# A change to a kernel

A Trainium2 kernel in Tile. Each change is traced through the code before it is run; then its result is given, and at the end why.

## The inputs

From the reference program:

~~~python
D_MODEL = 1024
BATCH = 1
SEQ = 512
DEPTH = 2
GRID_W = 64
CTX_LEN = 256
HEAD_DIM = 64
N_HEADS = D_MODEL // HEAD_DIM
HEADS_A = N_HEADS // 2
HEADS_B = N_HEADS - HEADS_A
GQA_GROUP = 4
KV_A = HEADS_A // GQA_GROUP
KV_B = HEADS_B // GQA_GROUP
WINDOW = 128
Q_BLOCK = 128
HEADS_C = D_MODEL // (2 * HEAD_DIM)
FFN_HIDDEN = ((8 * D_MODEL // 3 + 255) // 256) * 256
ROPE_THETA = 10000.0
EPS = 1e-6
NEG_INF = -1e30
N_EVEN = (DEPTH + 1) // 2
N_ODD = DEPTH // 2
EVEN_IN = (HEADS_A + 2 * KV_A + HEADS_B + 2 * KV_B) * HEAD_DIM
EVEN_OUT = (HEADS_A + HEADS_B) * HEAD_DIM
ODD_IN = 3 * 2 * HEADS_C * HEAD_DIM
ODD_OUT = HEADS_C * 2 * HEAD_DIM
kernel_name = "hybrid_dit_window_axial_diff_prefix"
_drawn_inputs = setup_inputs
def setup_inputs(seed: int = 0) -> dict:
    key = jax.random.key(seed)
    ks = jax.random.split(key, 26)
    f32 = jnp.float32
    def nrm(k, shape, s):
        return jax.random.normal(k, shape, f32) * s
    def gain(k, shape):
        return 1.0 + 0.02 * jax.random.normal(k, shape, f32)
    D, F, d = D_MODEL, FFN_HIDDEN, HEAD_DIM
    return {
        "x": nrm(ks[0], (BATCH, SEQ, D), 1.0),
        "c": nrm(ks[1], (BATCH, D), 1.0),
        "ctx": nrm(ks[2], (BATCH, CTX_LEN, D), 1.0),
        "c_ctx": nrm(ks[3], (D,), 1.0),
        "mod_w": nrm(ks[4], (DEPTH, D, 6 * D), 0.5 * D ** -0.5),
        "mod_b": nrm(ks[5], (DEPTH, 6 * D), 0.02),
        "norm_mix_w": gain(ks[6], (DEPTH, D)),
        "norm_ffn_w": gain(ks[7], (DEPTH, D)),
        "ev_w_in": nrm(ks[8], (N_EVEN, D, EVEN_IN), D ** -0.5),
        "ev_w_out": nrm(ks[9], (N_EVEN, EVEN_OUT, D), EVEN_OUT ** -0.5),
        "ev_qn_a": gain(ks[10], (N_EVEN, d)),
        "ev_kn_a": gain(ks[11], (N_EVEN, d)),
        "ev_qn_b": gain(ks[12], (N_EVEN, d)),
        "ev_kn_b": gain(ks[13], (N_EVEN, d)),
        "ev_sink_a": nrm(ks[14], (N_EVEN, HEADS_A), 0.5),
        "od_w_in": nrm(ks[15], (N_ODD, D, ODD_IN), D ** -0.5),
        "od_w_out": nrm(ks[16], (N_ODD, ODD_OUT, D), ODD_OUT ** -0.5),
        "od_qn": gain(ks[17], (N_ODD, d)),
        "od_kn": gain(ks[18], (N_ODD, d)),
        "od_lq1": nrm(ks[19], (N_ODD, d), 0.1),
        "od_lk1": nrm(ks[20], (N_ODD, d), 0.1),
        "od_lq2": nrm(ks[21], (N_ODD, d), 0.1),
        "od_lk2": nrm(ks[22], (N_ODD, d), 0.1),
        "od_subln": gain(ks[23], (N_ODD, 2 * d)),
        "ffn_w_in": nrm(ks[24], (DEPTH, D, 2 * F), D ** -0.5),
        "ffn_w_out": nrm(ks[25], (DEPTH, F, D), F ** -0.5),
    }
def setup_inputs(seed=0):
    import zlib
    import numpy as np
    out = dict(_drawn_inputs(seed))
    spreads = {}
    factors = {'norm_mix_w': 8.0,
     'norm_ffn_w': 6.625,
     'ev_qn_a': 8.0,
     'ev_kn_a': 8.0,
     'ev_qn_b': 8.0,
     'ev_kn_b': 8.0,
     'ev_sink_a': 8.0,
     'od_qn': 8.0,
     'od_kn': 8.0,
     'od_lq1': 8.0,
     'od_lk1': 8.0,
     'od_lq2': 37.516,
     'od_lk2': 8.0,
     'od_subln': 197.35}
    for name, (base, spread) in spreads.items():
        noise = np.random.default_rng([zlib.crc32(name.encode()), seed]).standard_normal(out[name].shape)
        drawn = base * np.exp(spread * noise) if base else spread * noise
        out[name] = __import__('jax').numpy.asarray(drawn.astype(out[name].dtype))
    for name, factor in factors.items():
        out[name] = (out[name] * factor).astype(out[name].dtype)
    return out
~~~

## The kernel

This version passes the check below.

~~~python
import math
from contextlib import ExitStack
import numpy as np
import concourse.bass as bass
import concourse.tile as tile
from concourse import mybir
from concourse._compat import with_exitstack
F32 = mybir.dt.float32
F32R = mybir.dt.float32r
BF16 = mybir.dt.bfloat16
AF = mybir.ActivationFunctionType
ALU = mybir.AluOpType
AX = mybir.AxisListType
AP = bass.AP
P = 128
D = 1024
KT = D // P
SEQ = 512
CTX = 256
NT = (SEQ + CTX) // P
NTX = SEQ // P
TOK = SEQ + CTX
HD = 64
FFN = 2816
NF = FFN // P
EPS = 1e-6
NEG = -1e30
GRID_W = 64
THETA = 10000.0
CTX_FIRST = (4, 5, 0, 1, 2, 3)
WB0, WB1 = 5, 5
MODS = (0, 0, 0, 2)
LAM_INIT = 0.8 - 0.6 * math.exp(-0.3)
C_ID, C_S2, C_MK, C_ONE = 0, 128, 130, 386
C_N = C_ONE + 128
def swap_pairs(ap):
    dims = [list(d) for d in ap.ap]
    step, n = dims[-1]
    return AP(ap.tensor, ap.offset + step, dims[:-1] + [[2 * step, n // 2], [-step, 2]])
def bc(ap, pos, n):
    dims = [list(d) for d in ap.ap]
    return AP(ap.tensor, ap.offset, dims[:pos] + [[0, n]] + dims[pos:])
def dram_rows(ap, n=P):
    return AP(ap.tensor, ap.offset, [[0, n]] + [list(d) for d in ap.ap])
@with_exitstack
def backbone(es: ExitStack, tc: tile.TileContext, x, c, ctx, c_ctx, mod_w, mod_b, norm_mix_w, norm_ffn_w,
             ev_w_in, ev_w_out, ev_qn_a, ev_kn_a, ev_qn_b, ev_kn_b, ev_sink_a,
             od_w_in, od_w_out, od_qn, od_kn, od_lq1, od_lk1, od_lq2, od_lk2, od_subln,
             ffn_w_in, ffn_w_out, consts, rope, out):
    nc = tc.nc
    PSUM = bass.MemoryType.PSUM
    cp = es.enter_context(tc.tile_pool(name="cp", bufs=1))
    keep = es.enter_context(tc.tile_pool(name="keep", bufs=1))
    small = es.enter_context(tc.tile_pool(name="small", bufs=6))
    p_sc = es.enter_context(tc.tile_pool(name="p_sc", bufs=2, space=PSUM))
    p_1 = es.enter_context(tc.tile_pool(name="p_1", bufs=1, space=PSUM))
    turn = {"acc": 0, "tr": 0}
    def phase_pool(name, side="left"):
        return tc.tile_pool(name=name, bufs=1, side=side, reuse_waits="tile")
    class Pool:
        def __init__(self, name, side="left"):
            self.cm = phase_pool(name, side)
            self.pool = self.cm.__enter__()
        def close(self):
            self.cm.__exit__(None, None, None)
    def raw_tile(shape, name):
        return keep.tile(shape, F32, name=name, tag="raw", bufs=2)
    def acc_tile(name, n=512, one=None):
        if one is None:
            one = turn["acc"] = 1 - turn["acc"]
        return p_1.tile([P, 512], F32, name=name, tag=f"acc{one}")[:, :n]
    def tr_tile(name, shape, dt=F32, one=None):
        if one is None:
            one = turn["tr"] = 1 - turn["tr"]
        return p_1.tile(shape, dt, name=name, tag=f"tr{one}")
    def f32(ap):
        return ap.bitcast(F32)
    cst = cp.tile([P, C_N], F32, name="cst")
    nc.sync.dma_start(cst, consts)
    rows = cp.tile([48, P], F32, name="rows")
    nc.scalar.dma_start(rows[0:8, :], c.rearrange("o (k p) -> (o k) p", p=P))
    nc.scalar.dma_start(rows[8:16, :], c_ctx.rearrange("(k p) -> k p", p=P))
    nc.scalar.dma_start(rows[16:32, :], norm_mix_w.rearrange("l (k p) -> (l k) p", p=P))
    nc.scalar.dma_start(rows[32:48, :], norm_ffn_w.rearrange("l (k p) -> (l k) p", p=P))
    brows = cp.tile([96, P], F32, name="brows")
    nc.scalar.dma_start(brows, mod_b.rearrange("l (k p) -> (l k) p", p=P))
    ident = cst[:, C_ID:C_ID + P]
    identr = cp.tile([P, P], F32R, name="identr")
    nc.scalar.copy(identr, ident)
    identb = cp.tile([P, P], BF16, name="identb")
    nc.scalar.copy(identb, ident)
    maskb = cp.tile([P, 2, P], BF16, name="maskb")
    nc.scalar.copy(maskb.rearrange("p a b -> p (a b)"), cst[:, C_MK:C_MK + 2 * P])
    neghalf = cp.tile([P, 8], F32, name="neghalf")
    nc.gpsimd.memset(neghalf, -0.5)
    nc.scalar.activation(rows[0:16, :], rows[0:16, :], AF.Silu)
    pcol = tr_tile("pcol", [P, 48])
    nc.tensor.transpose(pcol, rows, ident[0:48, 0:48])
    cols = cp.tile([P, 48], F32, name="cols")
    nc.vector.tensor_copy(cols, pcol)
    pb = tr_tile("pb", [P, 96])
    nc.tensor.transpose(pb, brows, ident[0:96, 0:96])
    bcol = cp.tile([P, 2, 6, KT], F32, name="bcol")
    nc.vector.tensor_copy(bcol.rearrange("p l j k -> p (l j k)"), pb)
    s_pad = cp.tile([P, KT, 32], F32, name="s_pad")
    nc.gpsimd.memset(s_pad, 0.0)
    nc.vector.tensor_copy(s_pad[:, :, 0:2], cols[:, 0:16].rearrange("p (i k) -> p k i", i=2))
    sel2 = cst[:, C_S2:C_S2 + 2]
    def rsqrt(ss, n, inv, tag):
        r = small.tile([P, n], F32, name="rs_" + tag, tag="rs_" + tag)
        nc.gpsimd.tensor_scalar(r, ss, inv, EPS, ALU.mult, ALU.add)
        nc.gpsimd.tensor_tensor(r, r, neghalf[:, :n], ALU.pow)
        return r
    modc = [cp.tile([P, 6, KT, 2], F32, name=f"modc{l}") for l in range(2)]
    aff = [cp.tile([P, 2, KT, 2], F32, name=f"aff{l}") for l in range(2)]
    def mod_chunk(l, part, n, width, pieces, new_tile, pool, bank, wide=None):
        c0 = part * D + n * width
        ps = p_1.tile([P, width], F32, name="mod", tag=bank) if wide is None else \
            wide.tile([P, 1024], F32, name="mod", tag="sc")[:, :width]
        kp = KT // pieces
        for pc in range(pieces):
            w = new_tile([P, kp, width], "modw")
            nc.sync.dma_start(
                w, mod_w[l, pc * kp * P:(pc + 1) * kp * P, c0:c0 + width].rearrange("(j p) n -> p j n", p=P))
            for a in range(kp):
                k = pc * kp + a
                j = k % 4
                nc.tensor.matmul(ps[32 * j:32 * j + 32, :], s_pad[:, k, :], w[:, a, :],
                                 start=k < 4, stop=k >= 4, tile_position=(0, 32 * j))
        r = pool.tile([P, width], F32, name="modr", tag="modr", bufs=2)
        nc.scalar.copy(r, ps)
        nb = width // P
        k0, k1 = n * nb, (n + 1) * nb
        pc2 = p_1.tile([P, nb, 2], F32, name="modcol", tag=bank)
        for b in range(nb):
            nc.tensor.matmul(pc2[:, b, :], r[:, b * P:(b + 1) * P], sel2, start=True, stop=True)
        nc.vector.tensor_tensor(modc[l][:, part, k0:k1, :], pc2, bc(bcol[:, l, part, k0:k1], 2, 2), ALU.add)
        if part in (1, 4):
            f = 0 if part == 1 else 1
            w0 = 16 + 16 * f + 8 * l
            nc.vector.scalar_tensor_tensor(aff[l][:, f, k0:k1], modc[l][:, part, k0:k1], 1.0,
                                           bc(cols[:, w0 + k0:w0 + k1], 2, 2), ALU.add, ALU.mult)
    def gate_rows(l, part, pool, n):
        res = []
        for i in range(n):
            g = pool.tile([P, D], F32, name=f"g{i}", tag=f"g{i}")
            for h in range(2):
                ps = acc_tile("gps")
                for k in range(4):
                    col = modc[l][:, part, 4 * h + k, i:i + 1]
                    nc.tensor.matmul(ps[:, k * P:(k + 1) * P], col.to_broadcast([P, P]), ident,
                                     start=True, stop=True)
                nc.scalar.copy(g[:, h * 512:(h + 1) * 512], ps)
            res.append(g)
        return res
    hT = [keep.tile([P, KT, TOK], F32R, name="hThi", tag="hThi"),
          keep.tile([P, KT, TOK], F32R, name="hTlo", tag="hTlo")]
    def norm_hT(t, xt, l, f, pool):
        i = 0 if t < NTX else 1
        h = pool.tile([P, D], F32, name="nh", tag="nh", bufs=1)
        ss = small.tile([P, 1], F32, name="nss", tag="nss")
        nc.scalar.activation(h, xt, AF.Square, accum_out=ss)
        r = rsqrt(ss, 1, 1.0 / D, "n")
        nc.scalar.activation(h, xt, AF.Copy, scale=r)
        hc = pool.tile([P, KT, P], F32, name="nhc", tag="nhc", bufs=1)
        for g in range(2):
            pt = tr_tile("npt", [P, 4, P], one=1)
            for k in range(4):
                nc.tensor.transpose(pt[:, k, :], h[:, (4 * g + k) * P:(4 * g + k + 1) * P], ident)
            for k in range(4):
                kk = 4 * g + k
                nc.vector.tensor_scalar(hc[:, kk, :], pt[:, k, :], aff[l][:, f, kk, i:i + 1],
                                        modc[l][:, 3 * f, kk, i:i + 1], ALU.mult, ALU.add)
        hi = hT[0][:, :, t * P:(t + 1) * P]
        nc.scalar.copy(hi, hc)
        nc.vector.tensor_sub(hT[1][:, :, t * P:(t + 1) * P], hc, f32(hi))
    def unit(pool, views, shape, bufs, name, sub=None):
        raw = raw_tile(shape, name + "r")
        for dst, src in views(raw):
            nc.sync.dma_start(dst, src)
        hi = pool.tile(shape, F32R, name=name + "h", tag="whi", bufs=bufs)
        lo = pool.tile(shape, F32R, name=name + "l", tag="wlo", bufs=bufs)
        nc.scalar.copy(hi, raw)
        (sub or nc.vector).tensor_sub(lo, raw, f32(hi))
        return hi, lo
    def load_x(t):
        xt = keep.tile([P, D], F32, name=f"x{t}", tag="xo", bufs=6)
        src = x[0, t * P:(t + 1) * P, :] if t < NTX else ctx[0, (t - NTX) * P:(t - NTX + 1) * P, :]
        nc.sync.dma_start(xt, src)
        return xt
    def rope_tables(pool, wq, wk):
        rp = raw_tile([P, NTX, 2, HD], "rp")
        nc.sync.dma_start(rp, rope)
        w = pool.tile([P, 2, HD], F32, name="rw", tag="rw")
        nc.sync.dma_start(w[:, 0, :], dram_rows(wq))
        nc.sync.dma_start(w[:, 1, :], dram_rows(wk))
        nc.vector.tensor_scalar(w[:, 0, :], w[:, 0, :], HD ** -0.5, None, ALU.mult)
        tb = pool.tile([P, 2, NTX, 2, HD], F32, name="rt", tag="rt")
        for j in range(2):
            nc.vector.tensor_tensor(tb[:, j, :, 0, :], rp[:, :, 0, :], bc(w[:, j, :], 1, NTX), ALU.mult)
            sw = swap_pairs(w[:, j, :])
            nc.vector.tensor_tensor(tb[:, j, :, 1, :].rearrange("p t (a b) -> p t a b", b=2),
                                    rp[:, :, 1, :].rearrange("p t (a b) -> p t a b", b=2),
                                    bc(sw, 1, NTX), ALU.mult)
        return w, tb
    def qk_norm_rope(ps, nq, nk, t, w, tb, pool):
        n = nq + nk
        sq = pool.tile([P, n * HD], F32, name="sq", tag="qz", bufs=2)
        nc.scalar.activation(sq, ps[:, :n * HD], AF.Square)
        ss = small.tile([P, n], F32, name="qss", tag="qss")
        nc.vector.tensor_reduce(ss, sq.rearrange("p (h d) -> p h d", d=HD), AX.X, ALU.add)
        r = rsqrt(ss, n, 1.0 / HD, "q")
        y = pool.tile([P, n, HD], F32, name="qy", tag="qy", bufs=2)
        nc.vector.tensor_tensor(y, ps[:, :n * HD].rearrange("p (h d) -> p h d", d=HD), bc(r, 2, HD), ALU.mult)
        parts = [(0, 0, nq), (1, nq, nk)]
        parts = [p for p in parts if p[2]]
        if t >= NTX:
            for j, h0, m in parts:
                nc.vector.tensor_tensor(y[:, h0:h0 + m], y[:, h0:h0 + m], bc(w[:, j, :], 1, m), ALU.mult)
            return y
        z = pool.tile([P, n, HD], F32, name="qz", tag="qz", bufs=2)
        for j, h0, m in parts:
            sn = tb[:, j, t, 1, :].rearrange("p (a b) -> p a b", b=2)
            ys = y[:, h0:h0 + m].rearrange("p h d -> p (h d)")
            for hh in range(1):
                nc.vector.tensor_tensor(
                    z[:, h0:h0 + m].rearrange("p h (a b) -> p h a b", b=2),
                    swap_pairs(y[:, h0:h0 + m]), bc(sn, 1, m), ALU.mult)
            nc.vector.tensor_tensor(y[:, h0:h0 + m], y[:, h0:h0 + m], bc(tb[:, j, t, 0, :], 1, m), ALU.mult)
        nc.vector.tensor_add(y, y, z)
        return y
    def project(ps, t, ws, c0, c1):
        hs = [hT[j][:, :, t * P:(t + 1) * P] for j in range(2)]
        for k in range(KT):
            whi, wlo = ws[k // 2]
            a, b = whi[:, k % 2, c0:c1], wlo[:, k % 2, c0:c1]
            nc.tensor.matmul(ps, hs[0][:, k, :], a, start=k == 0, stop=False)
            nc.tensor.matmul(ps, hs[0][:, k, :], b, start=False, stop=False)
            nc.tensor.matmul(ps, hs[1][:, k, :], a, start=False, stop=k == KT - 1)
    def residual(xt, ps, g, n, pool):
        tmp = pool.tile([P, 512], F32, name="rtmp", tag="rtmp", bufs=2)
        nc.vector.tensor_mul(tmp, ps, g[:, n * 512:(n + 1) * 512])
        nc.vector.tensor_add(xt[:, n * 512:(n + 1) * 512], xt[:, n * 512:(n + 1) * 512], tmp)
    def split(pool, src, shape, tag, bufs):
        hi = pool.tile(shape, F32R, name=tag + "h", tag=tag + "h", bufs=bufs)
        lo = pool.tile(shape, F32R, name=tag + "l", tag=tag + "l", bufs=bufs)
        nc.scalar.copy(hi, src)
        nc.vector.tensor_sub(lo, src, f32(hi))
        return hi, lo
    def transposed_probs(Pt, heads, tiles, pool):
        res = []
        per = 4 // heads
        for g0 in range(0, len(tiles), per):
            grp = tiles[g0:g0 + per]
            m = len(grp)
            pt = tr_tile("ppt", [P, per, heads, P])
            for a, kc in enumerate(grp):
                for hh in range(heads):
                    nc.tensor.transpose(pt[:, a, hh, :], Pt[:, hh, kc * P:(kc + 1) * P], ident)
            hi, lo = split(pool, pt[:, :m], [P, m, heads, P], "PT", 2)
            for a in range(m):
                res.append((hi[:, a], lo[:, a]))
        return res
    def in_proj0(b, tabs, wp, st, qp):
        qc, kc, vc = ((b * 256, 512 + 64 * b, 640 + 64 * b) if b < 2 else
                      (768 + (b - 2) * 256, 1280 + 64 * (b - 2), 1408 + 64 * (b - 2)))
        if b % 2 == 0:
            tabs[b // 2] = rope_tables(wp, *((ev_qn_a[0], ev_kn_a[0]) if b < 2 else (ev_qn_b[0], ev_kn_b[0])))
        w, tb = tabs[b // 2]
        ws = []
        for u in range(4):
            def views(raw, u=u):
                for c0, c1, s in ((0, 256, qc), (256, 320, kc), (320, 384, vc)):
                    yield raw[:, :, c0:c1], ev_w_in[0, u * 256:(u + 1) * 256, s:s + c1 - c0].rearrange(
                        "(j p) n -> p j n", p=P)
            ws.append(unit(wp, views, [P, 2, 384], WB0, "wi", nc.gpsimd if b else nc.vector))
        kT = st.tile([P, 2, TOK], F32R, name="kT", tag="kT", bufs=2)
        vv = st.tile([P, NT, 2, HD], F32R, name="vv", tag="vv", bufs=2)
        qs = {}
        late = None
        yield qs, kT, vv
        for t in CTX_FIRST:
            ps = acc_tile("inps", 384, one=0)
            project(ps, t, ws, 0, 384)
            raw = wp.tile([P, 384], F32, name="qkv", tag="qkv", bufs=2)
            nc.scalar.copy(raw, ps)
            nc.scalar.copy(vv[:, t, 0, :], raw[:, 320:384])
            nc.gpsimd.tensor_sub(vv[:, t, 1, :], raw[:, 320:384], f32(vv[:, t, 0, :]))
            y = qk_norm_rope(raw, 4, 1, t, w, tb, wp)
            qd = wp.tile([P, 4, 2, HD], F32R, name="qd", tag="qd", bufs=2)
            nc.scalar.copy(qd[:, :, 0, :], y[:, 0:4])
            nc.vector.tensor_sub(qd[:, :, 1, :], y[:, 0:4], f32(qd[:, :, 0, :]))
            kd = wp.tile([P, 2, 2, HD], F32R, name="kd", tag="kd", bufs=2)
            kb = bc(y[:, 4, :], 1, 2)
            nc.scalar.copy(kd[:, 0], kb)
            nc.gpsimd.tensor_sub(kd[:, 1], kb, f32(kd[:, 0]))
            if late:
                late()
            def late(t=t, qd=qd, kd=kd):
                pt = tr_tile("qpt", [P, 4, P], F32R)
                for h in range(4):
                    nc.tensor.transpose(pt[:, h, :], qd[:, h].rearrange("p a d -> p (a d)"), identr)
                qt = qp.tile([P, 4, P], F32R, name="qt", tag="qt", bufs=4 if qp is wp else 6)
                nc.scalar.copy(qt, f32(pt))
                qs[t] = qt
                pk = tr_tile("kpt", [P, 2, P], F32R)
                for j in range(2):
                    nc.tensor.transpose(pk[:, j, :], kd[:, j].rearrange("p a d -> p (a d)"), identr)
                nc.scalar.copy(kT[:, :, t * P:(t + 1) * P], f32(pk))
            if t == CTX_FIRST[-1]:
                late()
            yield
    def attend0(b, t, state, o_t, sink, negsink, mp):
        qs, kT, vv = state
        isA = b < 2
        if t >= NTX:
            xt0, nx = 0, 0
        elif isA:
            xt0 = max(t - 1, 0)
            nx = min(t + 2, NTX) - xt0
        else:
            xt0, nx = 0, NTX
        n = CTX + nx * P
        vt = [4, 5] + list(range(xt0, xt0 + nx))
        for hp in range(2):
            Pt = mp.tile([P, 2, TOK], F32, name="Pt", tag="Pt", bufs=2)
            nm = small.tile([P, 2], F32, name="nm", tag="nm")
            sm = small.tile([P, 2], F32, name="sm", tag="sm")
            hs = 4 * b + 2 * hp
            for hh in range(2):
                sc = p_sc.tile([P, 1024], F32, name="sc", tag="sc")
                q = qs[t][:, 2 * hp + hh, :]
                nc.tensor.matmul(sc[:, 256:512], q, kT[:, 0, SEQ:TOK], start=True, stop=False)
                nc.tensor.matmul(sc[:, 256:512], q, kT[:, 1, SEQ:TOK], start=False, stop=True)
                if nx:
                    k0, k1 = xt0 * P, (xt0 + nx) * P
                    masks = []
                    if isA and t > 0:
                        masks.append((t - 1 - xt0, 0))
                    if isA and t < NTX - 1:
                        masks.append((t + 1 - xt0, 1))
                    so = sc[:, 512:512 + nx * P]
                    nc.tensor.matmul(so, q, kT[:, 0, k0:k1], start=True, stop=False)
                    nc.tensor.matmul(so, q, kT[:, 1, k0:k1], start=False, stop=not masks)
                    for a, (kk, mk) in enumerate(masks):
                        nc.tensor.matmul(so[:, kk * P:(kk + 1) * P], identb, maskb[:, mk, :],
                                         start=False, stop=a == len(masks) - 1)
                s = sc[:, 256:256 + n]
                c1 = slice(hh, hh + 1)
                if isA:
                    mx = small.tile([P, 1], F32, name="mx", tag="mx")
                    nc.vector.tensor_reduce(mx, s, AX.X, ALU.max)
                    nc.vector.scalar_tensor_tensor(nm[:, c1], mx, -1.0, negsink[:, hs + hh:hs + hh + 1],
                                                   ALU.mult, ALU.min)
                else:
                    nc.vector.tensor_reduce(nm[:, c1], s, AX.X, ALU.max, negate=True)
                nc.scalar.activation(Pt[:, hh, :n], s, AF.Exp, bias=nm[:, c1], accum_out=sm[:, c1])
            if isA:
                es_ = small.tile([P, 2], F32, name="es", tag="es")
                nc.gpsimd.tensor_add(es_, nm, sink[:, hs:hs + 2])
                nc.scalar.activation(es_, es_, AF.Exp)
            if isA:
                nc.vector.tensor_add(sm, sm, es_)
            rc = small.tile([P, 2], F32, name="rc", tag="rc")
            nc.vector.reciprocal(rc, sm)
            nc.scalar.activation(Pt[:, 0, :n], Pt[:, 0, :n], AF.Copy, scale=rc[:, 0:1])
            nc.vector.tensor_scalar(Pt[:, 1, :n], Pt[:, 1, :n], rc[:, 1:2], None, ALU.mult)
            PT = transposed_probs(Pt, 2, list(range(n // P)), mp)
            av = acc_tile("av", 256, one=1)
            for a, (hi, lo) in enumerate(PT):
                v = vv[:, vt[a]].rearrange("p a d -> p (a d)")
                nc.tensor.matmul(av, v, hi.rearrange("p h q -> p (h q)"), start=a == 0, stop=False)
                nc.tensor.matmul(av, v, lo.rearrange("p h q -> p (h q)"), start=False, stop=a == len(PT) - 1)
            kt = 2 * b + hp
            tmp = mp.tile([P, P], F32, name="otmp", tag="otmp", bufs=2)
            nc.scalar.copy(tmp[0:64, :], av[64:128, 0:P])
            nc.scalar.copy(tmp[64:128, :], av[0:64, P:2 * P])
            nc.vector.tensor_add(o_t[t][0:64, kt, :], av[0:64, 0:P], tmp[0:64, :])
            nc.vector.tensor_add(o_t[t][64:128, kt, :], av[64:128, P:2 * P], tmp[64:128, :])
    def neg_lambda(mp):
        lqk = mp.tile([HD, 4], F32, name="lqk")
        for j, a in enumerate((od_lq1, od_lk1, od_lq2, od_lk2)):
            nc.sync.dma_start(lqk[:, j:j + 1], a.rearrange("o d -> d o"))
        lpr = mp.tile([HD, 2], F32, name="lpr")
        l3 = lqk.rearrange("p (a b) -> p a b", b=2)
        nc.vector.tensor_tensor(lpr, l3[:, :, 0], l3[:, :, 1], ALU.mult)
        lps = acc_tile("lps", 2, one=1)
        nc.tensor.matmul(lps, cst[0:HD, C_ONE:C_ONE + P], lpr, start=True, stop=True)
        lex = mp.tile([P, 2], F32, name="lex")
        nc.scalar.activation(lex, lps, AF.Exp)
        nlam = mp.tile([P, 1], F32, name="nlam")
        nc.vector.tensor_tensor(nlam, lex[:, 1:2], lex[:, 0:1], ALU.subtract)
        nc.vector.tensor_scalar(nlam, nlam, -LAM_INIT, None, ALU.add)
        return nlam
    def in_proj1(h, tabs, wp, st):
        w, tb = tabs
        ws = []
        for u in range(4):
            def views(raw, u=u):
                for j in range(3):
                    yield raw[:, :, j * P:(j + 1) * P], od_w_in[
                        0, u * 256:(u + 1) * 256, j * D + h * P:j * D + (h + 1) * P].rearrange(
                        "(j p) n -> p j n", p=P)
            ws.append(unit(wp, views, [P, 2, 384], WB1, "wi", nc.gpsimd if h else nc.vector))
        kT = st.tile([P, 2, TOK], F32R, name="kT", tag="kT")
        vv = st.tile([P, NT, 2, P], F32R, name="vv", tag="vv")
        qs = {}
        late = None
        yield qs, kT, vv
        for t in CTX_FIRST:
            nq = 2 if t < NTX else 0
            n = 384 if nq else 256
            ps = acc_tile("inps", n, one=0)
            project(ps, t, ws, 384 - n, 384)
            raw = wp.tile([P, 384], F32, name="qkv", tag="qkv", bufs=2)
            nc.scalar.copy(raw[:, :n], ps)
            v = raw[:, n - P:n]
            nc.scalar.copy(vv[:, t, 0, :], v)
            nc.gpsimd.tensor_sub(vv[:, t, 1, :], v, f32(vv[:, t, 0, :]))
            y = qk_norm_rope(raw, nq, 2, t, w, tb, wp)
            if nq:
                qd = wp.tile([P, 2, 2, 2, HD], F32R, name="qd", tag="qd", bufs=2)
                yb = bc(y[:, 0:2], 2, 2)
                nc.scalar.copy(qd[:, 0], yb)
                nc.vector.tensor_sub(qd[:, 1], yb, f32(qd[:, 0]))
            kd = wp.tile([P, 2, 2, HD], F32R, name="kd", tag="kd", bufs=2)
            nc.scalar.copy(kd[:, :, 0, :], y[:, nq:nq + 2])
            nc.gpsimd.tensor_sub(kd[:, :, 1, :], y[:, nq:nq + 2], f32(kd[:, :, 0, :]))
            if late:
                late()
            def late(t=t, nq=nq, qd=qd if nq else None, kd=kd):
                if nq:
                    pt = tr_tile("qpt", [P, 2, 2, P], F32R)
                    for j in range(2):
                        for a in range(2):
                            nc.tensor.transpose(pt[:, j, a, :], qd[:, j, a].rearrange("p a d -> p (a d)"), identr)
                    qt = st.tile([P, 2, 2, P], F32R, name="qt", tag="qt", bufs=4)
                    nc.scalar.copy(qt, f32(pt))
                    qs[t] = qt
                pk = tr_tile("kpt", [P, 2, P], F32R)
                for a in range(2):
                    nc.tensor.transpose(pk[:, a, :], kd[:, a].rearrange("p a d -> p (a d)"), identr)
                nc.scalar.copy(kT[:, :, t * P:(t + 1) * P], f32(pk))
            if t == CTX_FIRST[-1]:
                late()
            yield
    def attend1(h, t, state, o_t, nlam, subln, mp):
        qs, kT, vv = state
        mx = small.tile([P, 2], F32, name="mx", tag="mx")
        sm = small.tile([P, 2], F32, name="sm", tag="sm")
        E = []
        for a in range(2):
            sc = p_sc.tile([P, 1024], F32, name="sc", tag="sc")
            for s0, k0, k1 in ((256, SEQ, TOK), (512, 0, SEQ)):
                so = sc[:, s0:s0 + k1 - k0]
                nc.tensor.matmul(so, qs[t][:, 0, a, :], kT[:, a, k0:k1], start=True, stop=False)
                nc.tensor.matmul(so, qs[t][:, 1, a, :], kT[:, a, k0:k1], start=False, stop=True)
            s = sc[:, 256:256 + TOK]
            nc.vector.tensor_reduce(mx[:, a:a + 1], s, AX.X, ALU.max, negate=True)
            e = mp.tile([P, 1, TOK], F32, name="e", tag="e", bufs=4)
            nc.scalar.activation(e[:, 0], s, AF.Exp, bias=mx[:, a:a + 1], accum_out=sm[:, a:a + 1])
            E.append(e)
        rc = small.tile([P, 2], F32, name="rc", tag="rc")
        nc.vector.reciprocal(rc, sm)
        rt = small.tile([P, 1], F32, name="rt", tag="rt")
        nc.vector.scalar_tensor_tensor(rt, sm[:, 0:1], nlam, rc[:, 1:2], ALU.mult, ALU.mult)
        nc.vector.scalar_tensor_tensor(E[0][:, 0], E[1][:, 0], rt, E[0][:, 0], ALU.mult, ALU.add)
        PT = transposed_probs(E[0], 1, list(range(NT)), mp)
        av = acc_tile("av", 256, one=1)
        vt = [4, 5, 0, 1, 2, 3]
        for a, (hi, lo) in enumerate(PT):
            v = vv[:, vt[a]].rearrange("p a d -> p (a d)")
            nc.tensor.matmul(av, hi[:, 0], v, start=a == 0, stop=False)
            nc.tensor.matmul(av, lo[:, 0], v, start=False, stop=a == len(PT) - 1)
        o1 = mp.tile([P, P], F32, name="o1", tag="o1", bufs=2)
        nc.scalar.activation(o1, av[:, P:2 * P], AF.Copy, scale=rc[:, 0:1])
        oc = o_t[t][:, h * P:(h + 1) * P]
        nc.vector.scalar_tensor_tensor(oc, av[:, 0:P], rc[:, 0:1], o1, ALU.mult, ALU.add)
        ss = small.tile([P, 1], F32, name="oss", tag="oss")
        nc.scalar.activation(o1, oc, AF.Square, accum_out=ss)
        r = rsqrt(ss, 1, 1.0 / P, "o")
        nc.vector.scalar_tensor_tensor(oc, oc, r, subln, ALU.mult, ALU.mult)
    def out_units(wp, w_out):
        ws = []
        for k in range(KT):
            def views(raw, k=k):
                yield raw, w_out[0, k * P:(k + 1) * P, :]
            ws.append(unit(wp, views, [P, D], 8, "wo"))
        return ws
    def out_proj(l, ws, o_t, xs, ntok, op):
        g = gate_rows(l, 2, op, 2 if ntok > NTX else 1)
        def operand(t):
            if xs[t] is None:
                xs[t] = load_x(t)
            if l == 0:
                return split(op, o_t[t], [P, KT, P], "os", 2)
            ohi = op.tile([P, KT, P], F32R, name="osh", tag="osh", bufs=2)
            olo = op.tile([P, KT, P], F32R, name="osl", tag="osl", bufs=2)
            for q in range(2):
                pt = tr_tile("opt", [P, 4, P], one=0)
                for k in range(4):
                    kk = 4 * q + k
                    nc.tensor.transpose(pt[:, k, :], o_t[t][:, kk * P:(kk + 1) * P], ident)
                nc.scalar.copy(ohi[:, 4 * q:4 * q + 4], pt)
                nc.vector.tensor_sub(olo[:, 4 * q:4 * q + 4], pt, f32(ohi[:, 4 * q:4 * q + 4]))
            return ohi, olo
        nxt = operand(0)
        for t in range(ntok):
            ohi, olo = nxt
            if t + 1 < ntok:
                nxt = operand(t + 1)
            for n in range(2):
                ps = acc_tile("ops")
                for k in range(KT):
                    a, b = (z[:, n * 512:(n + 1) * 512] for z in ws[k])
                    nc.tensor.matmul(ps, ohi[:, k, :], a, start=k == 0, stop=False)
                    nc.tensor.matmul(ps, ohi[:, k, :], b, start=False, stop=False)
                    nc.tensor.matmul(ps, olo[:, k, :], a, start=False, stop=k == KT - 1)
                residual(xs[t], ps, g[0 if t < NTX else 1], n, op)
            norm_hT(t, xs[t], l, 1, op)
    def ffn(l, xs, ntok, wp, fp, done, mods=()):
        n_tok = ntok * P
        segs = [(0, SEQ)] + ([(SEQ, TOK)] if ntok > NTX else [])
        first_segs = segs if ntok > NTX else [(0, SEQ // 2), (SEQ // 2, SEQ)]
        g = None
        for p in range(NF // 2):
            def w_in(c0, name):
                res = []
                for u in range(2):
                    def views(raw, u=u):
                        yield raw, ffn_w_in[l, u * 512:(u + 1) * 512, c0:c0 + 256].rearrange(
                            "(j p) n -> p j n", p=P)
                    res.append(unit(wp, views, [P, 4, 256], 8, name))
                return res
            wg, wu = w_in(p * 256, "wg"), w_in(FFN + p * 256, "wu")
            wo = []
            for j in range(2):
                def views(raw, j=j):
                    yield raw, ffn_w_out[l, (2 * p + j) * P:(2 * p + j + 1) * P, :]
                wo.append(unit(wp, views, [P, D], 8, "wd"))
            hid = []
            for j in range(2):
                def half(w, ps, sgs):
                    for sg in sgs:
                        for k in range(KT):
                            whi, wlo = (z[:, k % 4, j * P:(j + 1) * P] for z in w[k // 4])
                            for a, b, q in ((whi, 0, 0), (whi, 1, 1), (wlo, 0, 2)):
                                for s0, s1 in sg:
                                    nc.tensor.matmul(ps[:, s0:s1], a, hT[b][:, k, s0:s1],
                                                     start=k == 0 and q == 0, stop=k == KT - 1 and q == 2)
                pg, pu = (p_sc.tile([P, 1024], F32, name=name, tag="sc") for name in ("pg", "pu"))
                if p == 0 and j == 0:
                    for s in first_segs:
                        half(wg, pg, [[s]])
                        half(wu, pu, [[s]])
                else:
                    half(wg, pg, [segs])
                    half(wu, pu, [segs])
                pg, pu = pg[:, :n_tok], pu[:, :n_tok]
                sg = fp.tile([P, n_tok], F32, name="sg", tag="sg", bufs=1)
                nc.scalar.activation(sg, pg, AF.Silu)
                nc.vector.tensor_mul(sg, sg, pu)
                hid.append(split(fp, sg, [P, n_tok], "hd", 4))
            for i, mod in enumerate(mods[(3 * p + 1 if p else 0):3 * p + 4]):
                mod_chunk(*mod, 256, 2, lambda shape, name: fp.tile(shape, F32, name=name, tag="mw"), fp, f"tr{i % 2}")
            if g is None:
                g = gate_rows(l, 5, fp, 2 if ntok > NTX else 1)
            for t in CTX_FIRST[:ntok] if ntok > NTX else range(ntok):
                for n in range(2):
                    ps = acc_tile("dps")
                    for j in range(2):
                        hh, hl = (z[:, t * P:(t + 1) * P] for z in hid[j])
                        a, b = (z[:, n * 512:(n + 1) * 512] for z in wo[j])
                        nc.tensor.matmul(ps, hh, a, start=j == 0, stop=False)
                        nc.tensor.matmul(ps, hh, b, start=False, stop=False)
                        nc.tensor.matmul(ps, hl, a, start=False, stop=j == 1)
                    residual(xs[t], ps, g[0 if t < NTX else 1], n, fp)
                if p == NF // 2 - 1:
                    done(t, fp)
    start = Pool("start")
    def start_mod(n):
        for part in range(2):
            new = [raw_tile if n == 3 and part == 0 else
                   (lambda shape, name: start.pool.tile(shape, F32, name=name, tag="mw", bufs=6))]
            mod_chunk(0, part, n, 256, 2, new[0], start.pool, f"acc{part}", p_sc)
    xs = {t: load_x(t) for t in CTX_FIRST[:2]}
    start_mod(0)
    start_mod(1)
    xs.update({t: load_x(t) for t in CTX_FIRST[2:]})
    xT = start.pool.tile([P, KT, TOK], F32, name="xT")
    for t in CTX_FIRST:
        h = start.pool.tile([P, D], F32, name="nh", tag="nh")
        ss = small.tile([P, 1], F32, name="nss", tag="nss")
        nc.scalar.activation(h, xs[t], AF.Square, accum_out=ss)
        nc.vector.tensor_scalar(h, xs[t], rsqrt(ss, 1, 1.0 / D, "n"), None, ALU.mult)
        for g in range(2):
            pt = tr_tile("npt", [P, 4, P])
            for k in range(4):
                nc.tensor.transpose(pt[:, k, :], h[:, (4 * g + k) * P:(4 * g + k + 1) * P], ident)
            nc.scalar.copy(xT[:, 4 * g:4 * g + 4, t * P:(t + 1) * P], pt)
    start_mod(2)
    start_mod(3)
    for k in range(KT):
        for i, (s0, s1) in ((1, (SEQ, TOK)), (0, (0, SEQ))):
            nc.vector.tensor_scalar(xT[:, k, s0:s1], xT[:, k, s0:s1], aff[0][:, 0, k, i:i + 1],
                                    modc[0][:, 0, k, i:i + 1], ALU.mult, ALU.add)
        nc.scalar.copy(hT[0][:, k, :], xT[:, k, :])
        nc.vector.tensor_sub(hT[1][:, k, :], xT[:, k, :], f32(hT[0][:, k, :]))
    mods = [(0, part, n) for part in (2, 3, 4) for n in range(4)]
    wp = Pool("mw0", "right")
    tabs = {}
    start.close()
    at = Pool("mix0")
    sink = at.pool.tile([P, 8], F32, name="sink")
    nc.sync.dma_start(sink, dram_rows(ev_sink_a[0]))
    negsink = at.pool.tile([P, 8], F32, name="negsink")
    nc.vector.tensor_scalar(negsink, sink, -1.0, None, ALU.mult)
    proj = in_proj0(0, tabs, wp.pool, at.pool, wp.pool)
    state = next(proj)
    for _ in proj:
        pass
    o_t = [keep.tile([P, KT, P], F32, name=f"o{t}", tag="xo", bufs=6) for t in range(NT)]
    for b in range(4):
        proj = in_proj0(b + 1, tabs, wp.pool, at.pool, (wp if b % 2 else at).pool) if b < 3 else None
        nxt = next(proj) if proj else None
        if b == 3:
            wp.close()
            wp = Pool("w0", "right")
            ws = out_units(wp.pool, ev_w_out)
        for t in CTX_FIRST if proj else range(NT):
            attend0(b, t, state, o_t, sink, negsink, at.pool)
            if proj:
                next(proj)
            for _ in range(MODS[b] if t % 2 or not proj else 0):
                if mods:
                    mod_chunk(*mods.pop(0), 256, 2, raw_tile, at.pool, "acc0")
        state = nxt
    at.close()
    op = Pool("op0")
    xs = [None] * NT
    out_proj(0, ws, o_t, xs, NT, op.pool)
    op.close()
    fp = Pool("ffn0")
    ffn(0, xs, NT, wp.pool, fp.pool, lambda t, pool: norm_hT(t, xs[t], 1, 0, pool),
        [(0, 5, n) for n in range(4)] + [(1, part, n) for part in range(6) for n in range(4)])
    wp.close()
    wp = Pool("mw1", "right")
    tabs = rope_tables(wp.pool, od_qn[0], od_kn[0])
    fp.close()
    more = Pool("more")
    at = Pool("mix1")
    subln = at.pool.tile([P, P], F32, name="subln")
    nc.sync.dma_start(subln, dram_rows(od_subln[0]))
    nc.vector.tensor_scalar(subln, subln, 1.0 - LAM_INIT, None, ALU.mult)
    nlam = neg_lambda(at.pool)
    odd = Pool("odd")
    even = Pool("even")
    proj = in_proj1(0, tabs, wp.pool, even.pool)
    state = next(proj)
    for _ in proj:
        pass
    o_t = [keep.tile([P, D], F32, name=f"o{t}", tag="xo", bufs=6) if t < 2 else
           more.pool.tile([P, D], F32, name=f"o{t}", tag="mo", bufs=2) for t in range(NTX)]
    for h in range(8):
        proj = in_proj1(h + 1, tabs, wp.pool, (even if h % 2 else odd).pool) if h < 7 else None
        nxt = next(proj) if proj else None
        if h == 7:
            wp.close()
            even.close()
            wp = Pool("w1", "right")
            ws = out_units(wp.pool, od_w_out)
        for t in range(NTX):
            attend1(h, t, state, o_t, nlam, subln, at.pool)
            if proj:
                for _ in range((2, 2, 1, 1)[t]):
                    next(proj)
        state = nxt
    odd.close()
    at.close()
    op = Pool("op1")
    out_proj(1, ws, o_t, xs, NTX, op.pool)
    op.close()
    more.close()
    fp = Pool("ffn1")
    ffn(1, xs, NTX, wp.pool, fp.pool,
        lambda t, pool: nc.sync.dma_start(out[0, t * P:(t + 1) * P, :], xs[t]))
    fp.close()
    wp.close()
def _constants():
    k = np.zeros((P, C_N), np.float32)
    p = np.arange(P)
    k[:, C_ID:C_ID + P] = np.eye(P)
    k[:, C_S2] = p % 32 == 0
    k[:, C_S2 + 1] = p % 32 == 1
    k[:, C_MK:C_MK + P] = np.where(p[None, :] >= p[:, None], 0.0, NEG)
    k[:, C_MK + P:C_MK + 2 * P] = np.where(p[None, :] <= p[:, None], 0.0, NEG)
    k[:, C_ONE:C_ONE + P] = 1.0
    t = np.arange(SEQ)
    nf = HD // 4
    inv = np.float32(THETA) ** (-np.arange(nf, dtype=np.float32) / np.float32(nf))
    ang = np.concatenate([(t // GRID_W).astype(np.float32)[:, None] * inv,
                          (t % GRID_W).astype(np.float32)[:, None] * inv], axis=-1).astype(np.float32)
    cos, sin = np.cos(ang), np.sin(ang)
    r = np.empty((SEQ, 2, HD), np.float32)
    r[:, 0] = np.repeat(cos, 2, axis=-1)
    r[:, 1, 0::2] = -sin
    r[:, 1, 1::2] = sin
    r = np.ascontiguousarray(r.reshape(NTX, P, 2, HD).transpose(1, 0, 2, 3))
    return {"consts": k, "rope": r}
_INS = ["x", "c", "ctx", "c_ctx", "mod_w", "mod_b", "norm_mix_w", "norm_ffn_w",
        "ev_w_in", "ev_w_out", "ev_qn_a", "ev_kn_a", "ev_qn_b", "ev_kn_b", "ev_sink_a",
        "od_w_in", "od_w_out", "od_qn", "od_kn", "od_lq1", "od_lk1", "od_lq2", "od_lk2", "od_subln",
        "ffn_w_in", "ffn_w_out", "consts", "rope"]
_OUTS = [((1, SEQ, D), "float32")]
def kernel(**inputs):
    import concourse.bacc as _bacc
    import concourse.tile as _tile
    from concourse import mybir as _mybir
    from concourse.bass_utils import run_bass_kernel_spmd as _run
    nc = _bacc.Bacc("TRN2", target_bir_lowering=False, num_devices=1)
    inputs = {**inputs, **_constants()}
    arrays, args = {}, []
    for name in _INS:
        a = np.ascontiguousarray(inputs[name])
        arrays[f"in_{name}_dram"] = a
        args.append(nc.dram_tensor(f"in_{name}_dram", a.shape, _mybir.dt.from_np(a.dtype), kind="ExternalInput").ap())
    for i, (shape, dtype) in enumerate(_OUTS):
        dt = _mybir.dt.from_np(np.dtype(dtype))
        args.append(nc.dram_tensor(f"out_{i}_dram", shape, dt, kind="ExternalOutput").ap())
    with _tile.TileContext(nc, schedule_with_timeline_sim=True) as tc:
        backbone(tc, *args)
    r = _run(nc, [arrays], core_ids=[0])
    got = tuple(r.results[0][f"out_{i}_dram"] for i in range(len(_OUTS)))
    return got[0]
~~~

## The check

Each version is built for the chip and then run in the instruction-level simulator with its race detector on. The run must end, and the outputs must be finite and agree with the reference within bounds. A version can fail by a data race, a semaphore race, a deadlock, NaN or inf, wrong values, a read of memory that it has not written, or a refusal by the build. The simulator fills memory that was never written with NaN and refuses most reads of bytes that still belong to an earlier tile. Tile gives a tile its slot at its first write; tiles of one tag take their slots in the order in which the code first writes them, while other ready work may be reordered; a deadlock over slots is found when the kernel is built.

## Change 1, to the kernel above

~~~diff
--- before.py
+++ after.py
@@ -310,7 +310,7 @@
             if t == CTX_FIRST[-1]:
                 late()
             yield
-    def attend0(b, t, state, o_t, sink, negsink, mp):
+    def attend0(b, t, hp, state, o_t, sink, negsink, mp):
         qs, kT, vv = state
         isA = b < 2
         if t >= NTX:
@@ -322,61 +322,61 @@
             xt0, nx = 0, NTX
         n = CTX + nx * P
         vt = [4, 5] + list(range(xt0, xt0 + nx))
-        for hp in range(2):
-            Pt = mp.tile([P, 2, TOK], F32, name="Pt", tag="Pt", bufs=2)
-            nm = small.tile([P, 2], F32, name="nm", tag="nm")
-            sm = small.tile([P, 2], F32, name="sm", tag="sm")
-            hs = 4 * b + 2 * hp
-            for hh in range(2):
-                sc = p_sc.tile([P, 1024], F32, name="sc", tag="sc")
-                q = qs[t][:, 2 * hp + hh, :]
-                nc.tensor.matmul(sc[:, 256:512], q, kT[:, 0, SEQ:TOK], start=True, stop=False)
-                nc.tensor.matmul(sc[:, 256:512], q, kT[:, 1, SEQ:TOK], start=False, stop=True)
-                if nx:
-                    k0, k1 = xt0 * P, (xt0 + nx) * P
-                    masks = []
-                    if isA and t > 0:
-                        masks.append((t - 1 - xt0, 0))
-                    if isA and t < NTX - 1:
-                        masks.append((t + 1 - xt0, 1))
-                    so = sc[:, 512:512 + nx * P]
-                    nc.tensor.matmul(so, q, kT[:, 0, k0:k1], start=True, stop=False)
-                    nc.tensor.matmul(so, q, kT[:, 1, k0:k1], start=False, stop=not masks)
-                    for a, (kk, mk) in enumerate(masks):
-                        nc.tensor.matmul(so[:, kk * P:(kk + 1) * P], identb, maskb[:, mk, :],
-                                         start=False, stop=a == len(masks) - 1)
-                s = sc[:, 256:256 + n]
-                c1 = slice(hh, hh + 1)
-                if isA:
-                    mx = small.tile([P, 1], F32, name="mx", tag="mx")
-                    nc.vector.tensor_reduce(mx, s, AX.X, ALU.max)
-                    nc.vector.scalar_tensor_tensor(nm[:, c1], mx, -1.0, negsink[:, hs + hh:hs + hh + 1],
-                                                   ALU.mult, ALU.min)
-                else:
-                    nc.vector.tensor_reduce(nm[:, c1], s, AX.X, ALU.max, negate=True)
-                nc.scalar.activation(Pt[:, hh, :n], s, AF.Exp, bias=nm[:, c1], accum_out=sm[:, c1])
+        Pt = mp.tile([P, 2, TOK], F32, name="Pt", tag="Pt", bufs=2)
+        nm = small.tile([P, 2], F32, name="nm", tag="nm")
+        sm = small.tile([P, 2], F32, name="sm", tag="sm")
+        hs = 4 * b + 2 * hp
+        for hh in range(2):
+            sc = p_sc.tile([P, 1024], F32, name="sc", tag="sc")
+            q = qs[t][:, 2 * hp + hh, :]
+            nc.tensor.matmul(sc[:, 256:512], q, kT[:, 0, SEQ:TOK], start=True, stop=False)
+            nc.tensor.matmul(sc[:, 256:512], q, kT[:, 1, SEQ:TOK], start=False, stop=True)
+            if nx:
+                k0, k1 = xt0 * P, (xt0 + nx) * P
+                masks = []
+                if isA and t > 0:
+                    masks.append((t - 1 - xt0, 0))
+                if isA and t < NTX - 1:
+                    masks.append((t + 1 - xt0, 1))
+                so = sc[:, 512:512 + nx * P]
+                nc.tensor.matmul(so, q, kT[:, 0, k0:k1], start=True, stop=False)
+                nc.tensor.matmul(so, q, kT[:, 1, k0:k1], start=False, stop=not masks)
+                for a, (kk, mk) in enumerate(masks):
+                    nc.tensor.matmul(so[:, kk * P:(kk + 1) * P], identb, maskb[:, mk, :],
+                                     start=False, stop=a == len(masks) - 1)
+            s = sc[:, 256:256 + n]
+            c1 = slice(hh, hh + 1)
             if isA:
-                es_ = small.tile([P, 2], F32, name="es", tag="es")
-                nc.gpsimd.tensor_add(es_, nm, sink[:, hs:hs + 2])
-                nc.scalar.activation(es_, es_, AF.Exp)
-            if isA:
-                nc.vector.tensor_add(sm, sm, es_)
-            rc = small.tile([P, 2], F32, name="rc", tag="rc")
-            nc.vector.reciprocal(rc, sm)
-            nc.scalar.activation(Pt[:, 0, :n], Pt[:, 0, :n], AF.Copy, scale=rc[:, 0:1])
-            nc.vector.tensor_scalar(Pt[:, 1, :n], Pt[:, 1, :n], rc[:, 1:2], None, ALU.mult)
-            PT = transposed_probs(Pt, 2, list(range(n // P)), mp)
-            av = acc_tile("av", 256, one=1)
-            for a, (hi, lo) in enumerate(PT):
-                v = vv[:, vt[a]].rearrange("p a d -> p (a d)")
-                nc.tensor.matmul(av, v, hi.rearrange("p h q -> p (h q)"), start=a == 0, stop=False)
-                nc.tensor.matmul(av, v, lo.rearrange("p h q -> p (h q)"), start=False, stop=a == len(PT) - 1)
-            kt = 2 * b + hp
-            tmp = mp.tile([P, P], F32, name="otmp", tag="otmp", bufs=2)
-            nc.scalar.copy(tmp[0:64, :], av[64:128, 0:P])
-            nc.scalar.copy(tmp[64:128, :], av[0:64, P:2 * P])
-            nc.vector.tensor_add(o_t[t][0:64, kt, :], av[0:64, 0:P], tmp[0:64, :])
-            nc.vector.tensor_add(o_t[t][64:128, kt, :], av[64:128, P:2 * P], tmp[64:128, :])
+                mx = small.tile([P, 1], F32, name="mx", tag="mx")
+                nc.vector.tensor_reduce(mx, s, AX.X, ALU.max)
+                nc.vector.scalar_tensor_tensor(nm[:, c1], mx, -1.0, negsink[:, hs + hh:hs + hh + 1],
+                                               ALU.mult, ALU.min)
+            else:
+                nc.vector.tensor_reduce(nm[:, c1], s, AX.X, ALU.max, negate=True)
+            nc.scalar.activation(Pt[:, hh, :n], s, AF.Exp, bias=nm[:, c1], accum_out=sm[:, c1])
+        if isA:
+            es_ = small.tile([P, 2], F32, name="es", tag="es")
+            nc.gpsimd.tensor_add(es_, nm, sink[:, hs:hs + 2])
+            nc.scalar.activation(es_, es_, AF.Exp)
+        if isA:
+            nc.vector.tensor_add(sm, sm, es_)
+        rc = small.tile([P, 2], F32, name="rc", tag="rc")
+        nc.vector.reciprocal(rc, sm)
+        nc.scalar.activation(Pt[:, 0, :n], Pt[:, 0, :n], AF.Copy, scale=rc[:, 0:1])
+        nc.vector.tensor_scalar(Pt[:, 1, :n], Pt[:, 1, :n], rc[:, 1:2], None, ALU.mult)
+        yield
+        PT = transposed_probs(Pt, 2, list(range(n // P)), mp)
+        av = acc_tile("av", 256, one=1)
+        for a, (hi, lo) in enumerate(PT):
+            v = vv[:, vt[a]].rearrange("p a d -> p (a d)")
+            nc.tensor.matmul(av, v, hi.rearrange("p h q -> p (h q)"), start=a == 0, stop=False)
+            nc.tensor.matmul(av, v, lo.rearrange("p h q -> p (h q)"), start=False, stop=a == len(PT) - 1)
+        kt = 2 * b + hp
+        tmp = mp.tile([P, P], F32, name="otmp", tag="otmp", bufs=2)
+        nc.scalar.copy(tmp[0:64, :], av[64:128, 0:P])
+        nc.scalar.copy(tmp[64:128, :], av[0:64, P:2 * P])
+        nc.vector.tensor_add(o_t[t][0:64, kt, :], av[0:64, 0:P], tmp[0:64, :])
+        nc.vector.tensor_add(o_t[t][64:128, kt, :], av[64:128, P:2 * P], tmp[64:128, :])
     def neg_lambda(mp):
         lqk = mp.tile([HD, 4], F32, name="lqk")
         for j, a in enumerate((od_lq1, od_lk1, od_lq2, od_lk2)):
@@ -465,6 +465,7 @@
         rt = small.tile([P, 1], F32, name="rt", tag="rt")
         nc.vector.scalar_tensor_tensor(rt, sm[:, 0:1], nlam, rc[:, 1:2], ALU.mult, ALU.mult)
         nc.vector.scalar_tensor_tensor(E[0][:, 0], E[1][:, 0], rt, E[0][:, 0], ALU.mult, ALU.add)
+        yield
         PT = transposed_probs(E[0], 1, list(range(NT)), mp)
         av = acc_tile("av", 256, one=1)
         vt = [4, 5, 0, 1, 2, 3]
@@ -577,6 +578,17 @@
                     residual(xs[t], ps, g[0 if t < NTX else 1], n, fp)
                 if p == NF // 2 - 1:
                     done(t, fp)
+    class Staggered:
+        def __init__(self):
+            self.last = ()
+        def push(self, gen):
+            next(gen)
+            self.flush()
+            self.last = gen
+        def flush(self):
+            for _ in self.last:
+                pass
+            self.last = ()
     start = Pool("start")
     def start_mod(n):
         for part in range(2):
@@ -620,7 +632,9 @@
     for _ in proj:
         pass
     o_t = [keep.tile([P, KT, P], F32, name=f"o{t}", tag="xo", bufs=6) for t in range(NT)]
+    att = Staggered()
     for b in range(4):
+        att.push(attend0(b, CTX_FIRST[0] if b < 3 else 0, 0, state, o_t, sink, negsink, at.pool))
         proj = in_proj0(b + 1, tabs, wp.pool, at.pool, (wp if b % 2 else at).pool) if b < 3 else None
         nxt = next(proj) if proj else None
         if b == 3:
@@ -628,13 +642,16 @@
             wp = Pool("w0", "right")
             ws = out_units(wp.pool, ev_w_out)
         for t in CTX_FIRST if proj else range(NT):
-            attend0(b, t, state, o_t, sink, negsink, at.pool)
+            for hp in range(2):
+                if (t, hp) != (CTX_FIRST[0] if proj else 0, 0):
+                    att.push(attend0(b, t, hp, state, o_t, sink, negsink, at.pool))
             if proj:
                 next(proj)
             for _ in range(MODS[b] if t % 2 or not proj else 0):
                 if mods:
                     mod_chunk(*mods.pop(0), 256, 2, raw_tile, at.pool, "acc0")
         state = nxt
+    att.flush()
     at.close()
     op = Pool("op0")
     xs = [None] * NT
@@ -662,6 +679,7 @@
     o_t = [keep.tile([P, D], F32, name=f"o{t}", tag="xo", bufs=6) if t < 2 else
            more.pool.tile([P, D], F32, name=f"o{t}", tag="mo", bufs=2) for t in range(NTX)]
     for h in range(8):
+        att.push(attend1(h, 0, state, o_t, nlam, subln, at.pool))
         proj = in_proj1(h + 1, tabs, wp.pool, (even if h % 2 else odd).pool) if h < 7 else None
         nxt = next(proj) if proj else None
         if h == 7:
@@ -670,11 +688,13 @@
             wp = Pool("w1", "right")
             ws = out_units(wp.pool, od_w_out)
         for t in range(NTX):
-            attend1(h, t, state, o_t, nlam, subln, at.pool)
+            if t:
+                att.push(attend1(h, t, state, o_t, nlam, subln, at.pool))
             if proj:
                 for _ in range((2, 2, 1, 1)[t]):
                     next(proj)
         state = nxt
+    att.flush()
     odd.close()
     at.close()
     op = Pool("op1")
~~~

### Trace

1. The hunks in order.
- `attend0` takes `hp` as an argument, loses its inner loop, and becomes a generator with one `yield` between the normalised `Pt` (SBUF, tag `Pt`) and the transposes (`tr0`/`tr1`), `av` (`acc1`), `otmp` and `o_t`.
- `attend1` gains a `yield` after the combined `E[0]` (tag `e`), before `PT`, `av`, `o1` and `oc`.
- `Staggered` is new. `push` runs the new head, then the older tail; `flush` finishes the last one.
- Even mixer: `att` is created, the first item of each `b` is pushed before `in_proj0(b + 1)`, the inner loop skips that item, and `att.flush()` runs before `at.close()`.
- Odd mixer: `attend1(h, 0, ...)` is pushed before `in_proj1(h + 1)`, the loop skips `t == 0`, and `att.flush()` runs before `odd.close()`.

2. Is the first even call malformed? It is `attend0(b, CTX_FIRST[0] if b < 3 else 0, 0, state, o_t, sink, negsink, at.pool)`. Against `(b, t, hp, state, ...)` this gives t=4, hp=0 for b=0, 1, 2 and t=0, hp=0 for b=3. The skip test `(t, hp) != (CTX_FIRST[0] if proj else 0, 0)` names the same pair, because `proj` is None only at b=3. Each b has 1 + 11 pushes, the original 12 items. The odd layer has 1 + 3 pushes for each h. No item is lost or doubled.

3. Which tail runs when? Push of (0,4,0): head, and `self.last` is an empty tuple. Push of (0,4,1): its head, then the tail of (0,4,0). At a middle trip, push of (1,0,0): its head, then the tail of (1,5,1). The last push is (3,5,1); its tail comes from `att.flush()`. `self.last` becomes `()` again, so the odd mixer starts empty. Generator locals keep `t`, `hp`, `vt`, `n`, `Pt` and `state`, so reassigning `state = nxt` does not alter a pending tail.

4. Are the `Pt` slots enough? `bufs=2`. Head k+1 takes its slot while Pt k is alive. Pt k-1 was read for the last time in tail k-1, emitted during push k, before head k+1. The most alive in code order is two. For `e`, `bufs=4` and each `attend1` takes two, but `E[1]` is last read before the `yield`: head k+1 with a pending k makes three, and tail k-1 came earlier. It closes with one slot to spare.

5. Small tiles have six slots. `attend0`'s tail reads none of `nm`, `sm`, `rc`. `attend1`'s tail reads `rc`, and `oc` comes before its own `oss`; two `rc` are alive at once. `rs_o` is only created and used in the tail. Nothing is held beyond six.

6. Does the tail at the boundary of b read a recycled `vv`? `vv` and `kT` have `bufs=2` in `at.pool`. At b=1 the order is: push (1,4,0), which flushes (0,3,1) and so reads `vv` of b=0; then `in_proj0(2)` makes the third `vv`. The last reader of the first slot is already emitted, so the third tile's wait falls on earlier instructions. The early push before `in_proj0` closes this.

7. The odd pools hold one `kT` and one `vv` each. h=0 lives in `even`, h=1 in `odd`. At h=1, push (1,0) flushes the tail of (0,3), whose `vv` is in `even`; then `in_proj1(2)` writes into `even`. At h=7, push (7,0) flushes (6,3), whose state is in `even`, before `even.close()`; the state of h=7 was made at h=6 in `odd`. The last tail runs before `odd.close()`, and `at.close()` follows, so `PT`, `o1` and `subln` are alive.

8. At b=3 `wp.close()` frees `w0`'s side. Queries of b=2 were made at b=1 in `wp` and are read only in heads, all emitted. Queries of b=3 were made at b=2 in `at`. The pending (3,0,0) reads `Pt` and `vv` from `at`. No access reaches a closed pool.

9. Are `qs[t]` entries present when a head runs earlier? The early push at b=1 needs `qs[4]`. `in_proj0(1)` had its first `next` and six more during b=0; the sixth calls `late()` for t=3. The odd layer gives 2+2+1+1 = 6. Every dictionary entry and its `kT` columns are emitted before the early head.

10. Do PSUM banks change? `sc` takes 2 x 2 banks, `acc0`, `acc1`, `tr0`, `tr1` one each: 8. `av` is always `acc1`; `inps` and the mixer's `mod` and `modcol` are `acc0`. A pending tail owns no PSUM tile across the `yield`: `sc` is last read by the exp in the head, and `ppt` and `av` are created after it. Every `av` group starts with `start=True` and is contiguous in code on TensorE, where the Trainium skill's TensorE page says matmuls start and complete in program order. The alternation of `turn["tr"]` only picks another bank; Tile supplies the waits.

11. Can the moved tails close a slot cycle? The delicate tag is `qt` in `wp`, four slots for six tiles (b=0 and b=2). The sixth, t=3, needs the score reads of t=5, whose exps need `Pt` slots, whose release needs `ppt` tiles on the tags that `qpt` also uses. For b=0 the relevant code order (all of the projection, then head (4,0), its tail's `ppt`) keeps the same `Pt`, `sc` and `ppt` sequence as before. For b=2 one thing differs: the tail of (1,3,1) now stands after the last `qpt`, so one `Pt` slot can still be taken when the heads of (2,4) begin.

12. Counting step 11 by strict code order per tag: heads (4,0), (4,1) and (5,0) need three `Pt` slots of two before (5,1) can score, so `ppt` of (4,0) would have to precede `qpt` of t=3. That count already ties a knot in the version that passes, so strict ordering between these unlike tiles, as counted here, does not describe the build. The count is therefore not evidence of a fault specific to this change. The later tail does reduce slack for b=2 by one `Pt`, and this remains the open risk.

13. Values. Are all output rows written before use? Tail (b,t,hp) writes `o_t[t][:, kt, :]` with `kt = 2 * b + hp`. The last write of each is emitted before `out_proj`, since `att.flush()` precedes it. In the odd mixer `oc` columns `h * P` are all written before `op1`. First writes of `o_t` on tag `xo` keep the order 4, 5, 0, 1, 2, 3. The arithmetic and operands are unchanged, so rounding does not move.

14. Weighing. Lifetimes, indices, pool closures and values close. The riskiest new access is the deferred tail's `v = vv[:, vt[a]]` across a change of b or h; it is closed by `att.push(...)` standing before `in_proj0(b + 1, ...)` and `in_proj1(h + 1, ...)`, and by `att.flush()` before the closes. The remaining doubt is a slot deadlock through `qt`, `Pt` and `tr` at b=2. The forecast is a pass, with a deadlock as the main alternative.

Verdict before the run: it passes the check (chance of passing: 66 in 100).

### Result

The version deadlocked.

~~~text
DeadlockException: Deadlock detected!
Tile x0_5136 (needed by I-5137, InstDMACopy from kernel.py::189) is waiting for a slot of tag 'xo' of pool 'keep' (bufs=6); all of that tag's slots are held by o0_837, o1_838, o2_839, o3_840, o4_841, o5_842.
Tile sc_3222 (needed by I-3223, InstMatmult from kernel.py::332) is waiting for a slot of tag 'sc' (without tag= or offset=, a tile's tag is its name) of pool 'p_sc' (bufs=2); all of that tag's slots are held by sc_3140, sc_3145.
Tile Pt_3137 (needed by I-3144, InstActivation from kernel.py::356) is waiting for a slot of tag 'Pt' (without tag= or offset=, a tile's tag is its name) of pool 'mix0' (bufs=2); all of that tag's slots are held by Pt_2919, Pt_3054.
Tile wor_4187 (needed by I-4188, InstDMACopy from kernel.py::180) is waiting for a slot of tag 'raw' of pool 'keep' (bufs=2); all of that tag's slots are held by wor_4175, wor_4181.
Tile vv_3136 (needed by I-3200, InstTensorCopy from kernel.py::287) is waiting for a slot of tag 'vv' (without tag= or offset=, a tile's tag is its name) of pool 'mix0' (bufs=2); all of that tag's slots are held by vv_2028, vv_901.
Tile ppt_3071 (needed by I-3072, InstMatmult from kernel.py::259) is waiting for a slot of tag 'tr1' of pool 'p_1' (bufs=1); all of that tag's slots are held by qpt_3043.
Tile qt_3048 (needed by I-3049, InstTensorCopy from kernel.py::304) is waiting for a slot of tag 'qt' (without tag= or offset=, a tile's tag is its name) of pool 'mw0' (bufs=4); all of that tag's slots are held by qt_2432, qt_2632, qt_2841, qt_3037.
Tile inps_3647 (needed by I-3648, InstMatmult from kernel.py::237) is waiting for a slot of tag 'acc0' of pool 'p_1' (bufs=1); all of that tag's slots are held by inps_3454.
Tile qkv_3479 (needed by I-3480, InstTensorCopy from kernel.py::286) is waiting for a slot of tag 'qkv' (without tag= or offset=, a tile's tag is its name) of pool 'mw0' (bufs=2); all of that tag's slots are held by qkv_3198, qkv_3316.
[cut]
~~~

## Trying a fix

Steps 11 and 12 name this knot as the open risk. qt_3048 (b=2, t=3) lacks one of four slots; qpt_3043 therefore holds tr1 against ppt_3071, Pt_2919 stays, and Pt_3137, then sc_3222, wait. A fifth qt slot reuses t=4's, whose scores are sc_3140 and sc_3145 at the latest.

~~~diff
--- before.py
+++ after.py
@@ -301,5 +301,5 @@
                 for h in range(4):
                     nc.tensor.transpose(pt[:, h, :], qd[:, h].rearrange("p a d -> p (a d)"), identr)
-                qt = qp.tile([P, 4, P], F32R, name="qt", tag="qt", bufs=4 if qp is wp else 6)
+                qt = qp.tile([P, 4, P], F32R, name="qt", tag="qt", bufs=5 if qp is wp else 6)
                 nc.scalar.copy(qt, f32(pt))
                 qs[t] = qt
~~~

With five slots the sixth query tile waits only for the scores of t=4, which need no third Pt, so tr1 frees and the tail of (1,3,1) can run. The new cost is 2 KiB per partition in mw0: by count about 58.5 KiB beside 54 KiB of start and roughly 90 KiB of persistent tiles, below 208 KiB. The odd mixer's four query tiles have four slots per pool. The cut part of the message leaves room for a second, hidden cycle. Chance of passing: 85 in 100.

The patched version passed the check.

The run confirms that with a fifth `qt` slot in `mw0` the build orders every instruction, the tiles fit and the check passes; the patched version was not run on a chip. It does not confirm the space total or which slot the last tile takes. The patch cures the fault and keeps the whole stagger, giving up only 2 KiB per partition. Another place, by the same reasoning but not run, is `att.flush()` before b=1's last `next(proj)`, at the cost of that overlap.

## Why change 1 failed

The rule is that tiles of one tag are first written in code order and each slot stays held until its last use; the stated check gives the order, the message the holders. Before the change tail (1,3,1) stood before the last query transposes. Then (2,4,1) transposed on the bank of the last `kpt`, which never waits for `qt`, and freed a `Pt` slot for (2,5,0).

On a chip. The build stops while the instructions are being ordered, so no program exists and nothing reaches a chip.

The trace in hindsight. Step 11 reached the exact place, "one `Pt` slot can still be taken when the heads of (2,4) begin". Step 12 kept it as a risk but weakened it: "That count already ties a knot in the version that passes". That count was wrong. It treated `tr0` and `tr1` as one queue. A context item has n=256, so one `ppt`, and successive context items take different banks. That alternation saves b=0 in both versions.

Step 10's remark that the alternation "only picks another bank" hid this. Running `turn["tr"]` by hand across `late()` and the moved tail, with `per = 4 // heads` = 2, would have shown that (1,3,1), with n=512, needs both banks, its first `ppt` behind the last `qpt` and its second behind the last `kpt`. The next `ppt`, for (2,4,0), is again behind that `qpt`, so neither `Pt` slot frees. Step 12 inferred from the passing result that strict order did not apply, instead of recounting. The patched version leaves that bank order alone and supplies the slot that `qpt` lacked.

To carry over. When a software-pipelining change moves a tail past a producer that shares its alternating PSUM tags, follow each tag separately and count how many tiles the tail needs on each, together with every slot held across the new `yield`. If a slot count seems to deadlock the passing kernel too, find the tile that escapes there before setting the count aside.
